# A change to a kernel

A Trainium2 kernel in raw Bass. Each change is traced through the code before it is run; then its result is given, and at the end why.

## The inputs

From the reference program:

~~~python
D_MODEL = 2048
BATCH = 1
SEQ = 256
DEPTH = 1
D_HGRN = D_MODEL // 2
HGRN_HEAD_DIM = 128
HGRN_HEADS = D_HGRN // HGRN_HEAD_DIM
D_CONV = D_MODEL - D_HGRN
D_MIX = D_HGRN + D_CONV
CONV_WIDTH = 3
CHUNK = 64
D_FF = -(-8 * D_MODEL // (3 * 256)) * 256
EPS = 1e-6
SPLIT_SIZES = (D_HGRN, D_HGRN, D_HGRN, D_HGRN, D_HGRN, D_CONV, D_CONV, D_CONV)
D_IN_PROJ = sum(SPLIT_SIZES)
SPLIT_OFFSETS = [int(o) for o in np.cumsum(SPLIT_SIZES)[:-1]]
N_HEADS_MLA = 8
Q_LORA_RANK = 512
KV_LORA_RANK = 512
QK_NOPE_DIM = 128
QK_ROPE_DIM = 64
QK_HEAD_DIM = QK_NOPE_DIM + QK_ROPE_DIM
V_HEAD_DIM = 128
MLA_WIDTH = N_HEADS_MLA * V_HEAD_DIM
N_HEADS_SB = 8
SB_HEAD_DIM = 128
SB_WIDTH = N_HEADS_SB * SB_HEAD_DIM
D_FF_2 = -(-8 * D_MODEL // (3 * 256)) * 256
D_IN = Q_LORA_RANK + KV_LORA_RANK + QK_ROPE_DIM + 3 * SB_WIDTH + 2 * D_MODEL
Q_BLOCK = 128
ROPE_THETA = 10000.0
_drawn_inputs = setup_inputs
def setup_inputs(seed=0):
    out = dict(first_inputs(seed))
    for name, value in second_inputs(seed + 1).items():
        if name != "x":
            out[name + "_2"] = value
    return out
def setup_inputs(seed=0):
    import zlib
    import numpy as np
    out = dict(_drawn_inputs(seed))
    spreads = {}
    factors = {'hgrn_norm_w': 6.934,
     'ffn_norm_w': 4.356,
     'final_norm_w': 2.677,
     'g_norm1_2': 7.138,
     'g_norm2_2': 4.209,
     'g_q_latent_2': 8.0,
     'g_kv_latent_2': 8.0,
     'g_q_head_2': 8.0,
     'g_k_head_2': 8.0}
    for name, (base, spread) in spreads.items():
        noise = np.random.default_rng([zlib.crc32(name.encode()), seed]).standard_normal(out[name].shape)
        drawn = base * np.exp(spread * noise) if base else spread * noise
        out[name] = __import__('jax').numpy.asarray(drawn.astype(out[name].dtype))
    for name, factor in factors.items():
        out[name] = (out[name] * factor).astype(out[name].dtype)
    return out
~~~

## The kernel

This version passes the check below. Parts that the changes do not touch are left out, as marked.

~~~python
from contextlib import ExitStack
import numpy as np
import concourse.bass as bass
from concourse import mybir
F32 = mybir.dt.float32
F32R = mybir.dt.float32r
U8 = mybir.dt.uint8
ALU = mybir.AluOpType
ACT = mybir.ActivationFunctionType
AX_X = mybir.AxisListType.X
ds = bass.ds
P = 128
S = 256
TT = S // P
D = 2048
KT = D // P
NB = 512
CK = 2
RING = 4
ADA_RING = 2
EPS = 1e-6
# ... lines 22 to 26 left out
GROUPS = HEADS // GH_HEADS
GW = GH_HEADS * P
LEVELS = 7
NOPE, ROPE, VD = 128, 64, 128
QH = NOPE + ROPE
LAT = 512
C_PE, C_SB, C_GA = 2 * LAT, 2 * LAT + ROPE, 2 * LAT + ROPE + 3 * DH
C_KV = HEADS * QH
TRI = 3 * P
ADA = 6 * D // NB
# ... lines 37 to 44 left out
    before = (r < t).astype(np.float32)
# ... lines 46 to 53 left out
    half = ROPE // 2
# ... lines 55 to 58 left out
def later(i):
    return not isinstance(i, int) or i > 0
class Count:
    def __init__(self, eng, sem):
        self.eng, self.sem, self.n, self.shift = eng, sem, 0, 0
    def done(self, ins):
        ins.then_inc(self.sem, 1)
        self.n += 1
        self.eng.wait_ge(self.sem, self.n + self.shift)
    def enter(self, i, first, per):
        self.shift, self.start, self.per = (i - first) * per, self.n, per
    def leave(self, rounds):
        assert self.n - self.start == self.per, (self.n - self.start, self.per)
        self.n, self.shift = self.start + self.per * rounds, 0
def build_program(nc, a, out):
    V, A, T = nc.vector, nc.scalar, nc.tensor
    with ExitStack() as ctx:
        def sb(name, shape, dt=F32, stack=ctx):
            return stack.enter_context(nc.sbuf_tensor(name, shape, dt))
        def sem(name):
            return ctx.enter_context(nc.semaphore(name))
        ada = sb("ada", [P, ADA * 4])
        raw = sb("raw", [P, RING, CK, NB])
        hi = sb("hi", [P, RING, CK, NB], F32R)
        lo = sb("lo", [P, RING, CK, NB], F32R)
        op_hi = sb("op_hi", [P, KT, S], F32R)
        op_lo = sb("op_lo", [P, KT, S], F32R)
# ... lines 86 to 101 left out
        small = sb("small", [P, 6, 32])
        mod = sb("mod", [P, KT])
        ident = plain[:, 0:P]
        after = plain[:, P:2 * P]
# ... lines 106 to 112 stand in the diff
            op2_hi = sb("op2_hi", [P, 4, S], F32R, stack=use)
            op2_gap = sb("op2_gap", [P, 7 * 8 * P], stack=use)
# ... lines 115 to 125 left out
            xw2 = sb("xw2", [P, TT, D], stack=use)
# ... lines 127 to 137 left out
            xn = sb("xn", [P, TT, D], stack=use)
            stage = sb("stage", [P, 2, CK, S], stack=use)
# ... lines 140 to 143 left out
            gt_row = sb("gt_row", [P, D], stack=use)
# ... lines 145 to 162 left out
                gt_tmp = sb("gt_tmp", [P, TT, NB], stack=inner)
            f_g = sb("f_g", [P, TT, NB], stack=use)
            f_a = sb("f_a", [P, TT, NB], stack=use)
            f_hi = sb("f_hi", [P, 2, CK, S], F32R, stack=use)
            f_lo = sb("f_lo", [P, 2, CK, S], F32R, stack=use)
# ... lines 168 to 198 left out
        with ExitStack() as use:
            acc = use.enter_context(nc.psum_tensor("acc", [P, 2, TT, NB], F32))
            tp = use.enter_context(nc.psum_tensor("tp", [P, 2, NB], F32))
            aux = use.enter_context(nc.psum_tensor("aux", [P, 2, NB], F32))
# ... lines 203 to 210 left out
        hi_ready, lo_ready = sem("hi_ready"), sem("lo_ready")
        chunk_used = sem("chunk_used")
# ... lines 213 to 217 left out
        sq_done, var_ready, root_ready, norm_ready = sem("squares_done"), sem("variance_ready"), sem("root_ready"), sem("norm_ready")
        tp_ready, stage_ready, op_ready = sem("transposed"), sem("stage_ready"), sem("operand_ready")
        s_out = sem("out_stored")
# ... lines 221 to 228 stand in the diff
        w_ada = chunks(a["w_ada_2"][0])
        CH, BL = {}, {}
# ... lines 231 to 237 left out
        OG = {}
# ... lines 239 to 242 left out
        def sp_chunk(sp, c, i, per, src, n=NB):
            if c >= RING or later(i):
                sp.wait_ge(lo_ready, i * per + c - RING + 1)
            sp.dma_start(raw[:, c % RING, :, 0:n], src).then_inc(raw_ready[c % RING], 16)
        def act_chunk(act, c, i, per, n=NB):
            k = c % RING
            act.wait_ge(raw_ready[k], i * (per // RING * 16) + 16 * (c // RING) + 16)
            if c >= RING or later(i):
                act.wait_ge(chunk_used, i * per + c - RING + 1)
            A.activation(hi[:, k, :, 0:n], raw[:, k, :, 0:n], ACT.Copy).then_inc(hi_ready, 1)
        def dve_chunk(dve, c, i, per, n=NB):
            k = c % RING
            dve.wait_ge(hi_ready, i * per + c + 1)
            V.tensor_tensor(lo[:, k, :, 0:n], raw[:, k, :, 0:n], hi[:, k, :, 0:n].bitcast(F32),
                            ALU.subtract).then_inc(lo_ready, 1)
        def pe_chunk(pe, c, i, per, into, kt, first, last, n=NB, left=(op_hi, op_lo), half=None, late=None):
            k = c % RING
            pe.wait_ge(lo_ready, i * per + c + 1)
            for t in range(TT):
                for kk in range(CK):
                    if late is not None and t == 0 and kk == 1:
                        pe.wait_ge(op_ready, late)
                    lh, ll = (o[:, kt + kk, t * P:(t + 1) * P] for o in left)
                    dst = into[:, t, 0:n]
                    T.matmul(dst, lh, hi[:, k, kk, 0:n], start=first and kk == 0, stop=False)
                    T.matmul(dst, lh, lo[:, k, kk, 0:n], start=False, stop=False)
                    mm = T.matmul(dst, ll, hi[:, k, kk, 0:n], start=False, stop=last and kk == CK - 1)
# ... lines 270 to 275 stand in the diff
        def turns(eng, n, body):
            body(0)
# ... lines 278 to 285 left out
        def sp_pairs(sp, name, n, src, also=None):
            def pair(i):
                for m in range(2):
                    for k in range(8):
                        sp_chunk(sp, CH[name] + 8 * m + k, i, 16, src(i, m, k))
# ... lines 291 to 297 stand in the diff
                if k == 0:
# ... lines 299 to 306 stand in the diff
            def pair(i):
# ... lines 308 to 322 left out
        def block_done(eng, name, i, m, parts=8):
            eng.wait_ge(chunk_used, i * (2 * parts) + CH[name] + parts * (m + 1))
        def norm_squares_only(act, n, t, src=None, into=None):
# ... lines 326 to 338 left out
        def norm_begin(dve, cd, n):
            dve.wait_ge(sq_done, TT * (n + 1))
            ss, v, r = (small[:, j, 0:TT] for j in (0, 1, 2))
            cd.done(V.tensor_scalar(v, ss, 1.0 / D, EPS, ALU.mult, ALU.add))
            V.reciprocal(r, v).then_inc(var_ready, 1)
        def norm_end(dve, cd, n):
            v, y, tmp = (small[:, j, 0:TT] for j in (1, 3, 4))
            dve.wait_ge(root_ready, n + 1)
            cd.done(V.tensor_tensor(tmp, y, y, ALU.mult))
# ... lines 348 to 383 stand in the diff
                G = g0 + g
                if G >= 2:
                    pe.wait_ge(stage_ready, CK * (G - 1))
# ... lines 387 to 392 left out
        def act_operand(act, g0, n, scale, bias=None, only=None):
            for g in range(n) if only is None else only:
# ... lines 395 to 398 left out
                for kk in range(CK):
                    m = CK * g + kk
                    A.activation(stage[:, G % 2, kk], tp[:, G % 2, kk * S:(kk + 1) * S], ACT.Identity,
                                 scale=scale(m) if scale else 1.0, bias=bias(m) if bias else 0.0).then_inc(stage_ready, 1)
        def dve_operand_by_tile(dve, cd, G, kt):
            for kk in range(CK):
                dve.wait_ge(stage_ready, CK * G + kk + 1)
# ... lines 406 to 411 stand in the diff
                dve.wait_ge(stage_ready, CK * (G + 1))
                cd.done(V.tensor_copy(op_hi[:, kt:kt + CK], stage[:, G % 2]))
                V.tensor_tensor(op_lo[:, kt:kt + CK], stage[:, G % 2], op_hi[:, kt:kt + CK].bitcast(F32),
                                ALU.subtract).then_inc(op_ready, 1)
        def pe_fed(pe, op, n, src):
            pe_operand(pe, OG[op], n, src, only=range(min(2, n)))
            def feed(k):
                if 0 < k and k + 1 < n:
                    pe_operand(pe, OG[op], n, src, only=[k + 1])
                if k < n:
                    pe.wait_ge(op_ready, OG[op] + k + 1)
            return feed
        s_table = sem("tables_loaded")
        def pe_busy(pe, n, width):
            for _ in range(n):
# ... lines 427 to 437 stand in the diff
                        dst = tp[:, G % 2, kk * S + t * P:kk * S + (t + 1) * P]
                        ins = T.transpose(dst, xn[:, t, c:c + P], ident)
# ... lines 440 to 452 stand in the diff
            return lambda k: act_operand(act, OG[op], n, scale, bias, only=[k]) if k < n else None
# ... lines 454 to 513 left out
        def dve_ada_at(dve, cd, n, ring, before=True):
# ... lines 515 to 520 left out
        def pe_ada_at(pe, n, before=True):
# ... lines 522 to 528 left out
        REC = (((4 * DH, ACT.Silu), (DH + NB, ACT.Copy), (2 * DH + NB, ACT.Copy)),
# ... lines 530 to 761 left out
            A.activation(small[:, 3, 0:4], small[:, 2, 0:4], ACT.Sqrt).then_inc(h_sem["root"], 1)
# ... lines 763 to 871 left out
            dve.wait_ge(h_sem["root"], g + 1)
# ... lines 873 to 1054 left out
        LEFT = (((op2_hi, op2_lo), 0), ((op2_hi, op2_lo), 2)) + tuple(((op_hi, op_lo), kt) for kt in (0, 2, 4, 6, 12, 14))
# ... lines 1056 to 1199 left out
        AHEAD = 3
        def act_ahead(act, name, ks):
            for k in ks:
                act_chunk(act, CH[name] + k, 0, 16)
        def dve_ahead(dve, name, ks):
            for k in ks:
                dve_chunk(dve, CH[name] + k, 0, 16)
        def act_gu(act, n, feed, roots=None):
            name, f = f"gu{n}", ff[n]
            p0 = BL[name] % 2
            def pair(i):
                for c, (m, k) in enumerate(pair_order(i)):
                    if m == 0 and not later(i):
                        feed(k)
                    if n == 1 or later(i) or c >= AHEAD:
                        act_chunk(act, CH[name] + c, i, 16)
                    if roots and not later(i):
                        if c in (8, 9):
                            norm_squares_only(act, roots, c - 8)
                        if c == 10:
                            norm_root(act, roots)
                    if c == (9 if later(i) else 13):
                        act.wait_ge(chunk_used, CH[name] + i * 16 + (8 if later(i) else 8 + TOGETHER))
                        if later(i):
                            act.wait_ge(f["ev"], i * 16)
                        elif roots:
                            act.wait_ge(norm_ready, TT * (roots + 1))
                        if roots:
                            for t in range(TT):
                                ins = A.activation(f_g[:, t], acc[:, p0, t], ACT.Silu, scale=small[:, 3, t:t + 1])
                        else:
                            ins = A.activation(f_g[:], acc[:, p0], ACT.Silu)
                        ins.then_inc(f["g"], 1)
                        act.wait_ge(f["g"], i + 1)
                        act.sem_inc(acc_free[p0])
                    if 0 <= c - 3 < TURN and later(i):
                        act_turn(act, n, i - 1, c - 3)
            turns(act, 11, pair)
# ... lines 1238 to 1255 left out
        def dve_gu(dve, cd, n, feed, roots=None, begun=None):
# ... lines 1257 to 1259 left out
            def pair(i, with_ada):
                if with_ada and not isinstance(i, int):
                    cd.enter(i, 1, 9)
                for c, (m, k) in enumerate(pair_order(i)):
# ... lines 1264 to 1279 left out
                    if with_ada:
                        ada_at(i, c)
# ... lines 1282 to 1288 stand in the diff
            gu_turns(dve, n, pair)
        def pe_gu(pe, n, feed):
            name = f"gu{n}"
            def at(with_ada):
                def f(i, k):
# ... lines 1294 to 1296 left out
                        pe_ada(pe, ADA - 1, 0)
                    elif n == 2 and isinstance(i, int) and k == 5:
# ... lines 1299 to 1311 stand in the diff
        def pe_row(pe, n, base):
            pe.wait_ge(ada_kept, base // 4 + 4)
            T.transpose(aux[0:KT, 0, 0:P], ada[:, base:base + KT], ident).then_inc(row_turned, 1)
# ... lines 1315 to 1317 left out
        def pool_row_out(pool, n):
            pool.wait_ge(row_kept, n + 1)
            pool.dma_start(gate_rows[n].rearrange("(k p) -> k p", p=P), gt_row[0:KT, 0:P]).then_inc(row_out, 16)
        def pool_row_in(pool, n):
            pool.wait_ge(row_out, 16 * n + 16)
# ... lines 1323 to 1332 stand in the diff
        def act_dn(act, n):
            f, c0 = ff[n], CH[f"dn{n}"]
            for j in range(STEPS):
                q, kc = dn_at(j)
                if j >= 2:
                    act.wait_ge(chunk_used, c0 + 2 * j - 2)
# ... lines 1339 to 1365 stand in the diff
                        dve_turn(dve, n, 10)
                    if j == 22:
                        readout(0, m)
                if n == 1 and j == 1:
                    dve_ada_keep(dve, A_DN1 - 1, 0)
                s = j - 2
                if n == 1 and s >= 0:
                    if s < DN1_ADA:
                        dve_ada(dve, cd, A_DN1 + s // 8, 0, s % 8, ada_ring2)
                    if s >= 8 and s % 8 == 1:
                        dve_ada_keep(dve, A_DN1 + s // 8 - 1, 0)
                if n == 1 and j == 23:
                    dve_eps_row(cd)
                if n == 1 and j == 24:
                    dve_modulation(dve, cd, 16, C_GN1, 8)
                if n == 1 and j in (32, 36):
                    t = (j - 32) // 4
                    dve.wait_ge(s_row, 16)
                    dve.wait_ge(x_added, 2)
                    dve.wait_ge(chunk_used, c0 + 2 * (30, 34)[t])
                    V.tensor_tensor(xw2[:, t, 0:HALF], x[:, t, 0:HALF], wrow[:, 0:HALF], ALU.mult).then_inc(xw_ready, 1)
# ... lines 1387 to 1392 stand in the diff
            cd.done(V.scalar_tensor_tensor(out=mod[:], in0=ada[:, base:base + KT], scalar=1.0, in1=cols[:, gain:gain + KT], op0=ALU.add, op1=ALU.mult))
        def pe_dn(pe, n, lo_done):
            f, c0, b = ff[n], CH[f"dn{n}"], BL[f"dn{n}"]
# ... lines 1396 to 1412 stand in the diff
        def readout_dn1(dve):
            def f(q, m):
# ... lines 1415 to 1423 left out
                for t in range(TT):
# ... lines 1425 to 1430 left out
                    V.tensor_tensor(xw2[:, t, c], x[:, t, c], wrow[:, c], ALU.mult).then_inc(xw_ready, 1)
                dve.sem_inc(acc_free[p])
            return f
        def act_norm_first(act):
            c2, c3 = slice(2 * NB, 3 * NB), slice(3 * NB, D)
# ... lines 1436 to 1475 stand in the diff
        def all_tiles(ring, c):
            return ring[:, c % RING].rearrange("p a (b n) -> p (a b) n", n=ROPE)
        C2 = CH["in2"]
        G_UP, G_SB, G_GATE, G_PP, G_OUT, G_END = (CH[n] - C2 for n in ("up", "in2b", "in2c", "pp", "out2", "gu2"))
# ... lines 1480 to 1555 left out
        added, tail = sem("added"), sem("last_scaled")
# ... lines 1557 to 1636 left out
        def act_stick(act, g, at):
# ... lines 1638 to 1659 left out
            if at == 14:
                act.wait_ge(sk["o"], g + 1)
                A.activation(y_b[:, 2 * g:2 * g + 2, :], aux[:, :, 0:S], ACT.Copy).then_inc(sk["op"], 1)
        def act_second(act):
# ... lines 1664 to 1673 stand in the diff
                        act_read2(act, n, proj[:, :, n * LAT:(n + 1) * LAT], ACT.Copy)
# ... lines 1675 to 1725 left out
                for b in range(3):
# ... lines 1727 to 1733 stand in the diff
                dve.wait_ge(m_load, 2 * 16)
                cd.done(V.tensor_copy(small[:, 4, 0:TT], m_pos[:]))
# ... lines 1736 to 1755 left out
                    V.tensor_scalar(c, c, small[:, 3, 2 * l + t:2 * l + t + 1], None, ALU.mult).then_inc(lt["ready"], 1)
# ... lines 1757 to 1798 left out
        def dve_stick(dve, cd, g, at):
# ... lines 1800 to 1808 left out
            if at == 11:
                dve.wait_ge(sk["b"], g + 1)
                dve.wait_ge(sk["tail"], g + 1)
                V.tensor_tensor(s_b[:], s_b[:], tp[:, :, 0:TRI], ALU.subtract).then_inc(sk["w"], 1)
            if at == 12:
                dve.wait_ge(sk["e"], g + 1)
# ... lines 1815 to 1829 stand in the diff
                if G == 11:
# ... lines 1831 to 1875 left out
                    dve.sem_inc(ml["root"])
# ... lines 1877 to 1892 left out
                if n is not None and 24 <= n < 32:
# ... lines 1894 to 1898 left out
                    if half:
                        dve.wait_ge(acc_free[p], freed2(n))
                        dve.wait_ge(acc_free[bank2(n - 1)], freed2(n - 1))
                        V.tensor_tensor(gate_cols(j), gate_cols(j), mine, ALU.add).then_inc(gated, 1)
# ... lines 1903 to 1905 left out
                if G_OUT + 1 <= G < G_OUT + 5:
# ... lines 1907 to 1915 stand in the diff
            if j < 2:
                pe.wait_ge(stage_ready, CK * (OG["h2"] + 8))
# ... lines 1918 to 2024 left out
        def pe_second(pe, h2):
            n = 0
            for G in range(G_END):
                c, into = C2 + G, acc[:, bank2(n)]
                if G == 0 or G - 1 in ENDS:
                    pe_acc_wait(pe, B2 + n, 0, 2)
                if G < 8:
                    h2(G)
                if G == 16:
# ... lines 2034 to 2040 stand in the diff
                    pe.wait_ge(lt["split"], kt // 2 + 1)
                    pe_chunk(pe, c, 0, 4, into, kt, k == 0, k == 1, left=(lat_hi, lat_lo))
# ... lines 2043 to 2045 left out
                elif G < G_OUT:
# ... lines 2047 to 2050 left out
                    else:
                        pe.wait_ge(yb_split, k + 1)
                        pe_chunk(pe, c, 0, 4, into, HEADS + CK * k, k == 0, k == 3)
                else:
# ... lines 2055 to 2061 stand in the diff
                    pe_latent(pe, G - 16)
                if G == 21:
# ... lines 2064 to 2080 left out
        dn_lo = {1: sem("dn1_lo"), 2: sem("dn2_lo")}
        block = ctx.enter_context(nc.Block())
        @block.sync
        def _(sp):
# ... lines 2085 to 2089 left out
            sp_dn(sp, 1, w_dn)
            sp_second(sp)
# ... lines 2092 to 2103 stand in the diff
            act_in1(act)
            act_rec(act)
            act_out1(act)
            feed = act_fed(act, "ffn1", 8, col(C_FFN))
            def ffn1_feed(k):
                if k == 4:
                    wait_free(act, "out1")
                feed(k)
            act_gu(act, 1, ffn1_feed, 1)
# ... lines 2113 to 2124 stand in the diff
            cd = Count(dve, s_dve)
            dve_start(dve)
            dve_in1(dve, cd)
            dve_rec(dve, cd)
            last = dve_out1(dve, cd)
# ... lines 2130 to 2136 stand in the diff
                    p = (BL[name] + m) % 2
                    whole = lambda: block_done(dve, name, i, m) if name == "out2" else dn_done(dve, name, i, m)
                    if name == "out2":
                        dve.wait_ge(x1_ready, TT)
                    dve.wait_ge(row_in, 16 if name == "out2" else 32)
                    c = slice(j * NB, (j + 1) * NB)
# ... lines 2143 to 2158 stand in the diff
                    V.tensor_tensor(x[:, :, c], x[:, :, c], gt_tmp[:], ALU.add).then_inc(added, 1)
                    dve.wait_ge(added, q0 + j + 1)
# ... lines 2161 to 2176 stand in the diff
            pe_in1(pe)
            pe_rec(pe)
# ... lines 2179 to 2218 left out
~~~

## The check

Each version is built for the chip and then run in the instruction-level simulator with its race detector on. The run must end, and the outputs must be finite and agree with the reference within bounds. A version can fail by a data race, a semaphore race, a deadlock, NaN or inf, wrong values, a read of memory that it has not written, or a refusal by the build. The simulator fills memory that was never written with NaN and refuses most reads of bytes that still belong to an earlier tile.

## Change 1, to the kernel above

~~~diff
--- before.py
+++ after.py
@@ -106,7 +106,7 @@
         ones = plain[:, 2 * P:3 * P]
         sbmask = plain[:, 3 * P:6 * P]
         quarters = plain[:, 6 * P:7 * P]
-        parts = sb("parts", [P, 2, TT, 4])
+        parts = sb("parts", [P, TT, 8])
         ada_part = sb("ada_part", [P, 16])
         align = sb("align", [P, 32])
         with ExitStack() as use:
@@ -221,8 +221,10 @@
         s_row = sem("row_loaded")
         x_added, xw_ready, part_done = sem("x_block_added"), sem("weighted"), sem("part_squares")
         first_tile, last_square = sem("first_tile_done"), sem("last_square")
-        norm_scaled = sem("norm_scaled_piece")
+        norm_rooted = sem("norm_rooted")
         op_half = sem("operand_first_tile_ready")
+        norm_scaled = [sem(f"norm_scaled_piece_tile{t}") for t in range(TT)]
+        seam_hi, seam_lo = sem("seam_operand_high"), sem("seam_operand_low")
         def chunks(w):
             return w.rearrange("(c k p) n -> c p k n", p=P, k=CK)
         w_in, w_out, w_gu, w_dn = (chunks(a[n][0]) for n in ("w_in", "w_out", "w_gate_up", "w_down"))
@@ -270,6 +272,37 @@
                 if t == 0 and half is not None:
                     mm.then_inc(half, 1)
             mm.then_inc(chunk_used, 1)
+        def pe_last_two(pe, c, into, lefts):
+            def products(t, j, last):
+                k = (c + j) % RING
+                (h, l), kt = lefts[j]
+                for kk in range(CK):
+                    lh, ll = (o[:, kt + kk, t * P:(t + 1) * P] for o in (h, l))
+                    dst = into[:, t]
+                    T.matmul(dst, lh, hi[:, k, kk], start=False, stop=False)
+                    T.matmul(dst, lh, lo[:, k, kk], start=False, stop=False)
+                    mm = T.matmul(dst, ll, hi[:, k, kk], start=False, stop=last and kk == CK - 1)
+                return mm
+            pe.wait_ge(lo_ready, c + 1)
+            products(0, 0, False)
+            pe.wait_ge(lo_ready, c + 2)
+            products(0, 1, True).then_inc(first_tile, 1)
+            products(1, 0, False).then_inc(chunk_used, 1)
+            products(1, 1, True).then_inc(chunk_used, 1)
+        def pe_seam_chunk(pe, c, i, per, into, n, G):
+            k = c % RING
+            pe.wait_ge(lo_ready, i * per + c + 1)
+            for kk in range(CK):
+                pe.wait_ge(seam_hi, CK * (n - 1) + kk + 1)
+                for t in range(TT):
+                    lh = op_hi[:, kk, t * P:(t + 1) * P]
+                    T.matmul(into[:, t], lh, hi[:, k, kk], start=kk == 0, stop=False)
+                    T.matmul(into[:, t], lh, lo[:, k, kk], start=False, stop=False)
+            for kk in range(CK):
+                pe.wait_ge(*((seam_lo, n) if kk == 0 else (op_ready, G + 1)))
+                for t in range(TT):
+                    mm = T.matmul(into[:, t], op_lo[:, kk, t * P:(t + 1) * P], hi[:, k, kk], start=False, stop=False)
+            mm.then_inc(chunk_used, 1)
         def pe_acc_wait(pe, b, i, per):
             if b >= 2 or later(i):
                 pe.wait_ge(acc_free[b % 2], i * (per // 2) + b // 2)
@@ -291,7 +324,7 @@
                         if also:
                             also(i, 8 * m + k)
             turns(sp, n, pair)
-        def pe_pair(pe, name, i, at=None, parts=8, kt0=0, feed=None, late=None):
+        def pe_pair(pe, name, i, at=None, parts=8, kt0=0, feed=None, seam=None):
             order = pair_order(i) if feed else [(m, k) for m in range(2) for k in range(parts)]
             for c, (m, k) in enumerate(order):
                 b = BL[name] + m
@@ -299,8 +332,10 @@
                     pe_acc_wait(pe, b, i, 2)
                 if feed and m == 0 and not later(i):
                     feed(k)
-                pe_chunk(pe, CH[name] + c, i, 2 * parts, acc[:, b % 2], kt0 + CK * k, k == 0, k == parts - 1,
-                         late=late if c == 0 and not later(i) else None)
+                if seam and c == 0 and not later(i):
+                    pe_seam_chunk(pe, CH[name], 0, 2 * parts, acc[:, b % 2], *seam)
+                else:
+                    pe_chunk(pe, CH[name] + c, i, 2 * parts, acc[:, b % 2], kt0 + CK * k, k == 0, k == parts - 1)
                 if at:
                     at(i, c)
         def split_pairs(eng, chunk, name, n, readout, parts=8, at=None, feed=None):
@@ -348,36 +383,43 @@
             cd.done(V.scalar_tensor_tensor(out=tmp, in0=v, scalar=-0.5, in1=tmp, op0=ALU.mult, op1=ALU.mult))
             cd.done(V.scalar_tensor_tensor(out=y, in0=tmp, scalar=1.5, in1=y, op0=ALU.add, op1=ALU.mult))
         HALF = D // 2
-        def part_squares(act, src, kind, t, j, c, junk, n):
-            A.activation(junk[:, 0:c.stop - c.start], src[:, t, c], ACT.Square, accum_out=parts[:, kind, t, j:j + 1]).then_inc(part_done, 1)
+        def part_squares(act, src, t, j, c, junk, n, scale=1.0):
+            A.activation(junk[:, 0:c.stop - c.start], src[:, t, c], ACT.Square, scale=scale, accum_out=parts[:, t, j:j + 1]).then_inc(part_done, 1)
             act.wait_ge(part_done, n)
         def root_table(act):
             A.activation(small[:, 4, 31:32], cols[:, 0:1], ACT.Sqrt)
-        def act_norm_root(act, n, w):
+        def act_norm_root(act, n, r, scale, eps):
             act.wait_ge(var_ready, n)
-            A.activation(small[:, 3, 0:w], small[:, 2, 0:w], ACT.Sqrt).then_inc(root_ready, 1)
-        def dve_norm_root(dve, cd, n, w):
-            v, r, y, tmp = (small[:, j, 0:w] for j in (1, 2, 3, 4))
-            V.reciprocal(r, v).then_inc(var_ready, 1)
+            A.activation(small[:, 2, r], small[:, 0, r], ACT.Sqrt, scale=scale, bias=eps).then_inc(root_ready, 1)
+        def dve_norm_sum(dve, r, columns):
+            V.tensor_reduce(small[:, 0, r], parts[:, :, columns], AX_X, ALU.add).then_inc(var_ready, 1)
+        def dve_norm_root(dve, cd, n, r, scale, eps):
+            ss, v, root, y, tmp = (small[:, j, r] for j in range(5))
+            dve.wait_ge(var_ready, n)
+            cd.done(V.tensor_scalar(v, ss, -0.5 * scale, -0.5 * eps, ALU.mult, ALU.add))
             dve.wait_ge(root_ready, n)
+            cd.done(V.reciprocal(y, root))
             cd.done(V.tensor_tensor(tmp, y, y, ALU.mult))
-            cd.done(V.scalar_tensor_tensor(out=tmp, in0=v, scalar=-0.5, in1=tmp, op0=ALU.mult, op1=ALU.mult))
-            cd.done(V.scalar_tensor_tensor(out=y, in0=tmp, scalar=1.5, in1=y, op0=ALU.add, op1=ALU.mult))
+            cd.done(V.tensor_tensor(tmp, v, tmp, ALU.mult))
+            V.scalar_tensor_tensor(out=y, in0=tmp, scalar=1.5, in1=y, op0=ALU.add, op1=ALU.mult).then_inc(norm_rooted, 1)
+            dve.wait_ge(norm_rooted, n - 2)
         SPREAD = (0, CK * P, 2 * CK * P, 4 * CK * P, D)
         def spread_of(g):
             return max(j for j in range(4) if SPREAD[j] <= g * CK * P)
         def dve_norm_spread(dve, src, js):
             for j in js:
                 c = slice(SPREAD[j], SPREAD[j + 1])
-                for t in range(TT):
-                    V.tensor_scalar(xn[:, t, c], src[:, t, c], small[:, 3, t:t + 1], None, ALU.mult).then_inc(norm_scaled, 1)
-        def dve_second_steps(dve, name, src):
+                V.tensor_scalar(xn[:, 0, c], src[:, 0, c], small[:, 3, 0:1], None, ALU.mult).then_inc(norm_scaled[0], 1)
+        def act_norm_spread(act, src, js):
+            for j in js:
+                c = slice(SPREAD[j], SPREAD[j + 1])
+                A.activation(xn[:, 1, c], src[:, 1, c], ACT.Copy, scale=small[:, 3, 1:2]).then_inc(norm_scaled[1], 1)
+        def dve_second_steps(dve, name, src, chunk_at):
             def after(g):
-                if g == 0:
-                    dve_norm_spread(dve, src, [2])
+                if g < 2:
+                    dve_norm_spread(dve, src, [g + 2])
+                if g == chunk_at:
                     dve_chunk(dve, CH[name] + 2, 0, 16)
-                if g == 1:
-                    dve_norm_spread(dve, src, [3])
             return after
         def pe_operand(pe, g0, n, src, only=None):
             for g in range(n) if only is None else only:
@@ -406,6 +448,18 @@
                 cd.done(V.tensor_copy(op_hi[:, kt + kk], stage[:, G % 2, kk]))
                 V.tensor_tensor(op_lo[:, kt + kk], stage[:, G % 2, kk], op_hi[:, kt + kk].bitcast(F32),
                                 ALU.subtract).then_inc(op_ready if kk == CK - 1 else op_half, 1)
+        def act_seam_operand(act, G, shift):
+            act.wait_ge(tp_ready, G + 1)
+            for dst, ready in ((op_hi, seam_hi), (stage[:, G % 2], stage_ready)):
+                for kk in range(CK):
+                    A.activation(dst[:, kk], tp[:, G % 2, kk * S:(kk + 1) * S], ACT.Identity,
+                                 scale=mod[:, kk:kk + 1], bias=ada[:, shift + kk:shift + kk + 1]).then_inc(ready, 1)
+        def dve_seam_operand(dve, n, G):
+            dve.wait_ge(seam_hi, CK * n)
+            for kk in range(CK):
+                dve.wait_ge(stage_ready, CK * G + kk + 1)
+                V.tensor_tensor(op_lo[:, kk], stage[:, G % 2, kk], op_hi[:, kk].bitcast(F32),
+                                ALU.subtract).then_inc(op_ready if kk == CK - 1 else seam_lo, 1)
         def dve_operand(dve, cd, g0, n, kt0, only=None):
             for g in range(n) if only is None else only:
                 G, kt = g0 + g, kt0 + CK * g
@@ -427,11 +481,12 @@
                 T.matmul(aux[:, 0, 0:width], ident, plain[:, 0:width], start=True, stop=True)
         def pe_normed(pe, op, n):
             pe.wait_ge(s_table, 2 * 16)
-            pe_busy(pe, 5, NB)
+            pe_busy(pe, 3, NB)
             def operand(g):
                 G = OG[op] + g
                 pe.wait_ge(stage_ready, CK * (G - 1))
-                pe.wait_ge(norm_scaled, TT * (4 * (n - 1) + spread_of(g) + 1))
+                for t in range(TT):
+                    pe.wait_ge(norm_scaled[t], 4 * (n - 1) + spread_of(g) + 1)
                 for kk in range(CK):
                     for t in range(TT):
                         c = (CK * g + kk) * P
@@ -440,13 +495,10 @@
                 ins.then_inc(tp_ready, 1)
             operand(0)
             operand(1)
-            pe_busy(pe, 1, NB)
             def feed(k):
                 if 0 < k < 7:
                     operand(k + 1)
-                if k == 0:
-                    pe.wait_ge(op_half, n + 1)
-                elif k < 8:
+                if 0 < k < 8:
                     pe.wait_ge(op_ready, OG[op] + k + 1)
             return feed
         def act_fed(act, op, n, scale, bias=None):
@@ -1282,7 +1334,7 @@
                     elif n == 2 and isinstance(i, int) and c == 2:
                         dve_ada_keep(dve, ADA - 1, 0)
                     elif n == 2 and isinstance(i, int) and c == 6:
-                        dve.wait_ge(added, 5)
+                        dve.wait_ge(added, 6)
                         dve_row(dve, 1)
                 if with_ada and not isinstance(i, int):
                     cd.leave(10 if n == 1 else 3)
@@ -1299,13 +1351,19 @@
                         pe_row(pe, 1, 80)
                 return f
             gu_turns(pe, n, lambda i, with_ada: pe_pair(pe, name, i, at(with_ada), feed=feed,
-                                                                late=OG["ffn2"] + 1 if n == 2 else None))
+                                                                seam=(2, OG["ffn2"]) if n == 2 else None))
             if n == 1:
                 pe_ada(pe, A_DN1 - 1, 0)
         STEPS = 44
         DN1_ADA = 5 * 8
         def dn_at(j):
             return j // 22, j % 22
+        def dn_chunks(j):
+            if j < STEPS - 2:
+                return [(2 * j + m, j, m) for m in range(2)]
+            if j == STEPS - 2:
+                return [(2 * j, j, 0)]
+            return [(2 * j - 1, j, 0), (2 * j, j - 1, 1), (2 * j + 1, j, 1)]
         row_out, row_in = sem("gate_row_stored"), sem("gate_row_spread")
         row_turned, row_kept = sem("gate_row_transposed"), sem("gate_row_kept")
         gate_rows = nc.dram_tensor("gate_rows", (2, D), F32, kind="Internal").ap()
@@ -1323,10 +1381,10 @@
             pool.dma_start(gt_row[:], gate_rows[n].unsqueeze(0).to_broadcast([P, D])).then_inc(row_in, 16)
         def sp_dn(sp, n, w):
             for j in range(STEPS):
-                q, kc = dn_at(j)
-                for m in range(2):
+                for c, step, m in dn_chunks(j):
+                    q, kc = dn_at(step)
                     c0 = (2 * q + m) * NB
-                    sp_chunk(sp, CH[f"dn{n}"] + 2 * j + m, 0, 4, w[kc][:, :, c0:c0 + NB])
+                    sp_chunk(sp, CH[f"dn{n}"] + c, 0, 4, w[kc][:, :, c0:c0 + NB])
                 s = j - 2
                 if n == 1 and 0 <= s < DN1_ADA:
                     sp_ada(sp, A_DN1 + s // 8, 0, s % 8, ada_ring2)
@@ -1339,27 +1397,27 @@
                 if q == 0 and kc % 2 == 0:
                     act.wait_ge(f["ev"], 8 * (kc + 2))
                 A.activation(f_hi[:, j % 2], hid[:, 2 * kc:2 * kc + 2, :], ACT.Copy).then_inc(f["sp"], 1)
-                for m in range(2):
-                    act_chunk(act, c0 + 2 * j + m, 0, 4)
+                for c, _, m in dn_chunks(j):
+                    act_chunk(act, c0 + c, 0, 4)
                     if m == 0 and 0 <= j - 2 < TURN:
                         act_turn(act, n, 10, j - 2)
                 if n == 1 and j in (34, 35):
                     if j == 34:
                         root_table(act)
                         act.wait_ge(x_added, 2)
-                    part_squares(act, x, 0, j - 34, 0, slice(0, HALF), xn[:, 0], 1 + j - 34)
+                    part_squares(act, x, j - 34, 0, slice(0, HALF), xn[:, 0], 1 + j - 34, ROOT_EPS)
                 if n == 1 and j in (36, 38):
                     t = (j - 36) // 2
                     act.wait_ge(xw_ready, t + 1)
-                    part_squares(act, xw2, 1, t, 0, slice(0, HALF), xn[:, 0], 3 + t)
+                    part_squares(act, xw2, t, 3, slice(0, HALF), xn[:, 0], 3 + t)
         def dve_dn(dve, cd, n, lo_done, readout, roots=None):
             f, c0 = ff[n], CH[f"dn{n}"]
             for j in range(STEPS):
                 q, kc = dn_at(j)
                 dve.wait_ge(f["sp"], j + 1)
                 V.tensor_tensor(f_lo[:, j % 2], hid[:, 2 * kc:2 * kc + 2, :], f_hi[:, j % 2].bitcast(F32), ALU.subtract).then_inc(lo_done, 1)
-                for m in range(2):
-                    dve_chunk(dve, c0 + 2 * j + m, 0, 4)
+                for c, _, m in dn_chunks(j):
+                    dve_chunk(dve, c0 + c, 0, 4)
                     if j == 1 and m == 0:
                         dve_product(dve, n, 10, roots)
                     if j == 1 and m == 1:
@@ -1387,6 +1445,8 @@
             if n == 1:
                 dve_ahead(dve, "in2", range(1))
             readout(1, 0)
+            if n == 1:
+                dve_ahead(dve, "in2", range(1, 2))
             readout(1, 1)
         def dve_modulation(dve, cd, base, gain, kept):
             dve.wait_ge(ada_kept, kept)
@@ -1396,17 +1456,25 @@
             for j in range(STEPS):
                 q, kc = dn_at(j)
                 pe.wait_ge(lo_done, j + 1)
-                for m in range(2):
+                for c, step, m in dn_chunks(j):
                     if kc == 0:
                         pe_acc_wait(pe, b + 2 * q + m, 0, 2)
-                    pe_chunk(pe, c0 + 2 * j + m, 0, 4, acc[:, (b + m) % 2], 0, kc == 0, kc == 21, left=(f_hi[:, j % 2], f_lo[:, j % 2]),
+                    if j == STEPS - 1 and m == 1:
+                        continue
+                    pe_chunk(pe, c0 + c, 0, 4, acc[:, (b + m) % 2], 0, kc == 0, kc == 21, left=(f_hi[:, step % 2], f_lo[:, step % 2]),
                              half=first_tile if j == STEPS - 1 else None)
+                if j == STEPS - 1:
+                    pe_last_two(pe, c0 + 2 * j, acc[:, (b + 1) % 2], [((f_hi[:, step % 2], f_lo[:, step % 2]), 0) for step in (j - 1, j)])
                 s = j - 2
                 if n == 1 and 0 <= s < DN1_ADA and s % 8 == 7:
                     pe_ada(pe, A_DN1 + s // 8, 0)
         def dn_done(dve, name, q, m):
-            dve.wait_ge(chunk_used, CH[name] + 44 * q + 43 + m)
+            dve.wait_ge(chunk_used, CH[name] + 44 * q + 43 + m - (q == 1 and m == 0))
         EPS_ROW = small[:, 5, 12:16]
+        ROOT_EPS = EPS ** 0.5
+        EPS_FIRST, EPS_SECOND = EPS_ROW[:, 0:1], EPS_ROW[:, TT:TT + 1]
+        H3 = (slice(3 * NB, 3 * NB + NB // 2), slice(3 * NB + NB // 2, D))
+        HB = (slice(0, NB // 2), slice(NB // 2, NB))
         def dve_eps_row(cd):
             cd.done(V.memset(EPS_ROW[:, 0:TT], EPS * EPS))
             cd.done(V.memset(EPS_ROW[:, TT:2 * TT], EPS))
@@ -1436,40 +1504,45 @@
             junk = xn[:, 0]
             for t in range(TT):
                 act.wait_ge(x_added, 3 + t)
-                part_squares(act, x, 0, t, 1, c2, junk, 5 + 2 * t)
+                part_squares(act, x, t, 1, c2, junk, 5 + 2 * t, ROOT_EPS)
                 act.wait_ge(xw_ready, 3 + t)
-                part_squares(act, xw2, 1, t, 1, c2, junk, 6 + 2 * t)
+                part_squares(act, xw2, t, 4, c2, junk, 6 + 2 * t)
             act.wait_ge(x_added, 5)
-            part_squares(act, x, 0, 0, 2, c3, junk, 9)
+            part_squares(act, x, 0, 2, c3, junk, 9, ROOT_EPS)
             act.wait_ge(xw_ready, 5)
-            part_squares(act, xw2, 1, 0, 2, c3, junk, 10)
+            part_squares(act, xw2, 0, 5, c3, junk, 10)
             act.wait_ge(x_added, 6)
-            part_squares(act, x, 0, 1, 2, c3, junk, 11)
-            act_norm_root(act, 3, 4)
+            part_squares(act, x, 1, 2, c3, junk, 11, ROOT_EPS)
+            act_norm_root(act, 3, slice(0, TT), 1.0 / D, EPS_FIRST)
+            act.wait_ge(norm_rooted, 1)
+            act_norm_spread(act, xw2, (0, 1))
         def dve_norm_first(dve, cd):
             dve.wait_ge(xw_ready, 6)
             w = xw2[:, 1, 3 * NB:]
             V.scalar_tensor_tensor(out=xn[:, 1, 0:NB], in0=w, scalar=1.0, in1=w, op0=ALU.mult, op1=ALU.mult,
-                                   accum_out=parts[:, 1, 1, 2:3]).then_inc(last_square, 1)
+                                   accum_out=parts[:, 1, 5:6]).then_inc(last_square, 1)
             dve.wait_ge(last_square, 1)
             dve.wait_ge(part_done, 11)
-            ss, w, v = small[:, 0], small[:, 0, 0:4], small[:, 1, 0:4]
-            cd.done(V.tensor_reduce(ss[:, 2:6], parts[:, :, :, 0:3].rearrange("p k t j -> p (k t) j"), AX_X, ALU.add))
-            cd.done(V.scalar_tensor_tensor(out=ss[:, 0:2], in0=ss[:, 2:4], scalar=EPS, in1=ss[:, 4:6], op0=ALU.mult, op1=ALU.add))
-            cd.done(V.scalar_tensor_tensor(out=v, in0=w, scalar=1.0 / D, in1=EPS_ROW, op0=ALU.mult, op1=ALU.add))
-            dve_norm_root(dve, cd, 3, 4)
+            dve_norm_sum(dve, slice(0, TT), slice(0, 6))
+            dve_norm_root(dve, cd, 3, slice(0, TT), 1.0 / D, EPS * EPS)
             dve_norm_spread(dve, xw2, (0, 1))
         def act_norm_second(act):
-            for t in range(TT):
-                act.wait_ge(added, 4 + t)
-                part_squares(act, x, 0, t, 3, slice(3 * NB, D), xn[:, 1], 18 + t)
-            act_norm_root(act, 4, TT)
+            act.wait_ge(added, 4)
+            part_squares(act, x, 0, 3, slice(3 * NB, D), xn[:, 1], 18)
+            act.wait_ge(added, 5)
+            part_squares(act, x, 1, 3, H3[0], xn[:, 1], 19)
+            act_norm_root(act, 5, slice(0, TT), 1.0 / D, EPS_SECOND)
+            act.wait_ge(norm_rooted, 3)
+            act_norm_spread(act, x, (0, 1))
         def dve_norm_second(dve, cd):
+            dve.wait_ge(added, 6)
+            w = x[:, 1, H3[1]]
+            V.scalar_tensor_tensor(out=xn[:, 0, HALF:HALF + NB // 2], in0=w, scalar=1.0, in1=w, op0=ALU.mult, op1=ALU.mult,
+                                   accum_out=parts[:, 1, 4:5]).then_inc(last_square, 1)
+            dve.wait_ge(last_square, 2)
             dve.wait_ge(part_done, 11 + 8)
-            ss, v = small[:, 0, 0:TT], small[:, 1, 0:TT]
-            cd.done(V.tensor_reduce(ss, parts[:, 0], AX_X, ALU.add))
-            cd.done(V.tensor_scalar(v, ss, 1.0 / D, EPS, ALU.mult, ALU.add))
-            dve_norm_root(dve, cd, 4, TT)
+            dve_norm_sum(dve, slice(0, TT), slice(0, 5))
+            dve_norm_root(dve, cd, 5, slice(0, TT), 1.0 / D, EPS)
             dve_norm_spread(dve, x, (0, 1))
         w_in2, w_out2, w_gu2, w_dn2 = (chunks(a[n][0]) for n in ("w_in_2", "w_out_2", "w_ffn_in_2", "w_ffn_out_2"))
         w_uq, w_ukv, w_pa, w_pb = (chunks(a[n][0]) for n in ("w_uq_2", "w_ukv_2", "w_proj_mla_2", "w_proj_sb_2"))
@@ -1664,10 +1737,18 @@
             h2 = lambda g: act_operand(act, OG["h2"], 8, lambda m: mod[:, m:m + 1], lambda m: ada[:, m:m + 1], only=[g])
             merged = lambda g: act_operand(act, OG["merged"], 8, None, only=[g])
             for G in range(G_END):
-                if G < 8:
+                if G == 0:
+                    act_seam_operand(act, OG["h2"], 0)
+                elif G < 8:
                     h2(G)
+                if G == 1:
+                    act_norm_spread(act, xw2, (2,))
+                    act_ahead(act, "in2", range(2, AHEAD))
+                    act_norm_spread(act, xw2, (3,))
                 if G >= AHEAD:
                     act_chunk(act, C2 + G, 0, 4)
+                if G == 8:
+                    act_norm_root(act, 4, slice(TT, 2 * TT), 1.0 / (EPS * D), EPS_SECOND)
                 n = ENDS.get(G - 3)
                 if n is not None:
                     if n < 2:
@@ -1727,7 +1808,7 @@
                     if G == G_OUT + 8 * b + 11:
                         act.wait_ge(added, b + 1)
                         for t in range(TT):
-                            part_squares(act, x, 0, t, b, slice(b * NB, (b + 1) * NB), xn[:, 1], 12 + 2 * b + t)
+                            part_squares(act, x, t, b, slice(b * NB, (b + 1) * NB), xn[:, 1], 12 + 2 * b + t)
         def dve_angles(dve, cd, part):
             r, n, tmp = m_ang[:, 2], m_ang[:, 3], m_ang[:, 0]
             if part == 0:
@@ -1815,15 +1896,19 @@
                 V.tensor_tensor(s_b[:], s_b[:], heads_of(sbmask), ALU.mult).then_inc(sk["a"], 1)
         def dve_second(dve, cd, out_readout):
             merged = lambda g: dve_operand(dve, cd, OG["merged"], 8, 0, only=[g])
-            after = dve_second_steps(dve, "in2", xw2)
+            after = dve_second_steps(dve, "in2", xw2, 1)
             for G in range(G_END):
                 if G == 0:
-                    dve_operand_by_tile(dve, cd, OG["h2"], 0)
+                    dve_seam_operand(dve, 1, OG["h2"])
                 elif G < 8:
                     dve_operand(dve, cd, OG["h2"], 8, 0, only=[G])
                 after(G)
                 if G >= AHEAD:
                     dve_chunk(dve, C2 + G, 0, 4)
+                if G == 7:
+                    dve_norm_sum(dve, slice(TT, 2 * TT), slice(0, 3))
+                if G == 8:
+                    dve_norm_root(dve, cd, 4, slice(TT, 2 * TT), 1.0 / (EPS * D), EPS)
                 if G in (9, 10):
                     t = G - 9
                     V.tensor_scalar(x[:, t], xw2[:, t], small[:, 3, TT + t:TT + t + 1], None, ALU.mult).then_inc(x1_ready, 1)
@@ -1907,9 +1992,10 @@
                     merged(4 + G - (G_OUT + 1))
                 if G == G_OUT + 14:
                     dve_modulation(dve, cd, 64, C_GN2, 20)
+                    cd.done(V.memset(parts[:, 0, 4:5], 0.0))
                 if n is not None and 32 <= n:
                     out_readout((n - 32) // 2, n % 2)
-            dve_ahead(dve, "gu2", range(1))
+            dve_ahead(dve, "gu2", range(2))
             out_readout(1, 1)
         def pe_latent(pe, j):
             pe.wait_ge(lt["ready"], 2 * (j // 2) + 2)
@@ -2034,7 +2120,10 @@
                     pe_key_product(pe, c, B2 + n)
                 elif G < G_UP:
                     k = G % 8 if G < 16 else G - 17
-                    pe_chunk(pe, c, 0, 4, into, CK * k, k == 0, k == 7, late=OG["h2"] + 1 if G == 0 else None)
+                    if G == 0:
+                        pe_seam_chunk(pe, c, 0, 4, into, 1, OG["h2"])
+                    else:
+                        pe_chunk(pe, c, 0, 4, into, CK * k, k == 0, k == 7)
                 elif G < G_SB:
                     k = (G - G_UP) % 2
                     kt = CK * k + (0 if G - G_UP < 6 else 4)
@@ -2055,7 +2144,10 @@
                     k = (G - G_OUT) % 8
                     if G < G_OUT + 8:
                         pe.wait_ge(op_ready, OG["merged"] + k + 1)
-                    pe_chunk(pe, c, 0, 4, into, CK * k, k == 0, k == 7, half=first_tile if G == G_END - 1 else None)
+                    if G == G_END - 2:
+                        pe_last_two(pe, c, into, [((op_hi, op_lo), CK * (k + j)) for j in range(2)])
+                    elif G < G_END - 2:
+                        pe_chunk(pe, c, 0, 4, into, CK * k, k == 0, k == 7)
                 if G in ENDS:
                     n += 1
                 if 16 <= G < 16 + LG:
@@ -2092,12 +2184,12 @@
             sp_gu(sp, 2, w_gu2)
             sp_dn(sp, 2, w_dn2)
             for j in range(3):
-                sp.wait_ge(added, 5 + j + 1)
+                sp.wait_ge(added, 6 + j + 1)
                 sp.dma_start(out[0][:, j * NB:(j + 1) * NB].rearrange("(t p) n -> p t n", p=P), x[:, :, j * NB:(j + 1) * NB]).then_inc(s_out, 16)
-            for t in range(TT):
-                sp.wait_ge(added, 9 + t)
-                sp.dma_start(out[0][t * P:(t + 1) * P, 3 * NB:], x[:, t, 3 * NB:]).then_inc(s_out, 16)
-            sp.wait_ge(s_out, 80)
+            for i, (t, cx) in enumerate(((0, slice(3 * NB, D)), (1, H3[0]), (1, H3[1]))):
+                sp.wait_ge(added, 10 + i)
+                sp.dma_start(out[0][t * P:(t + 1) * P, cx], x[:, t, cx]).then_inc(s_out, 16)
+            sp.wait_ge(s_out, 96)
         @block.scalar
         def _(act):
             act_start(act)
@@ -2113,12 +2205,20 @@
             act_dn(act, 1)
             act_ahead(act, "in2", range(2))
             act_norm_first(act)
-            act_ahead(act, "in2", range(2, AHEAD))
             act_second(act)
             act_ahead(act, "gu2", range(2))
             act_norm_second(act)
-            act_ahead(act, "gu2", range(2, AHEAD))
-            act_gu(act, 2, act_fed(act, "ffn2", 8, lambda m: mod[:, m:m + 1], lambda m: ada[:, 48 + m:49 + m]))
+            ffn2 = act_fed(act, "ffn2", 8, lambda m: mod[:, m:m + 1], lambda m: ada[:, 48 + m:49 + m])
+            def ffn2_feed(k):
+                if k == 0:
+                    act_seam_operand(act, OG["ffn2"], 48)
+                else:
+                    ffn2(k)
+                if k < 2:
+                    act_norm_spread(act, x, (k + 2,))
+                if k == 0:
+                    act_ahead(act, "gu2", range(2, AHEAD))
+            act_gu(act, 2, ffn2_feed)
             act_dn(act, 2)
         @block.vector
         def _(dve):
@@ -2130,7 +2230,6 @@
             dve_gu(dve, cd, 1, dve_fed(dve, cd, "ffn1", 8), 1, last)
             dve_dn(dve, cd, 1, dn_lo[1], readout_dn1(dve), 1)
             dve_norm_first(dve, cd)
-            dve_ahead(dve, "in2", range(1, 2))
             def readout2(name, q0):
                 def f(i, m):
                     j = 2 * i + m
@@ -2143,16 +2242,16 @@
                     if j < 3:
                         whole()
                     if j == 3:
-                        for t in range(TT):
-                            if t == 0:
+                        for i, (t, cx, ca) in enumerate([(0, c, slice(0, NB))] + [(1, H3[h], HB[h]) for h in range(2)]):
+                            if i == 0:
                                 dve.wait_ge(first_tile, 3 if name == "out2" else 5)
                             else:
                                 whole()
-                            V.tensor_tensor(gt_tmp[:, t], acc[:, p, t], gt_row[:, c], ALU.mult).then_inc(tail, 1)
-                            dve.wait_ge(tail, (0 if name == "out2" else TT) + t + 1)
-                            V.tensor_tensor(x[:, t, c], x[:, t, c], gt_tmp[:, t], ALU.add).then_inc(added, 1)
+                            V.tensor_tensor(gt_tmp[:, t, ca], acc[:, p, t, ca], gt_row[:, cx], ALU.mult).then_inc(tail, 1)
+                            dve.wait_ge(tail, (0 if name == "out2" else 3) + i + 1)
+                            V.tensor_tensor(x[:, t, cx], x[:, t, cx], gt_tmp[:, t, ca], ALU.add).then_inc(added, 1)
                         dve.sem_inc(acc_free[p])
-                        dve.wait_ge(added, q0 + j + TT)
+                        dve.wait_ge(added, q0 + j + 3)
                         return
                     V.tensor_tensor(gt_tmp[:], acc[:, p], gt_row[:, c].unsqueeze(1).to_broadcast([P, TT, NB]), ALU.mult).then_inc(acc_free[p], 1)
                     dve.wait_ge(acc_free[p], (BL[name] + j) // 2 + 1)
@@ -2161,16 +2260,15 @@
                 return f
             dve_second(dve, cd, readout2("out2", 0))
             dve_norm_second(dve, cd)
-            dve_ahead(dve, "gu2", range(1, 2))
-            after = dve_second_steps(dve, "gu2", x)
+            after = dve_second_steps(dve, "gu2", x, 0)
             def ffn2_feed(k):
                 if k == 0:
-                    dve_operand_by_tile(dve, cd, OG["ffn2"], 0)
+                    dve_seam_operand(dve, 2, OG["ffn2"])
                 elif k < 8:
                     dve_operand(dve, cd, OG["ffn2"], 8, 0, only=[k])
                 after(k)
             dve_gu(dve, cd, 2, ffn2_feed)
-            dve_dn(dve, cd, 2, dn_lo[2], readout2("dn2", 5))
+            dve_dn(dve, cd, 2, dn_lo[2], readout2("dn2", 6))
         @block.tensor
         def _(pe):
             pe_start(pe)
~~~

### Trace

1. The diff, hunk by hunk.
 - `parts` becomes `[P, TT, 8]`, still 16 floats.
 - New semaphores: `norm_rooted`, two `norm_scaled`, `seam_hi`, `seam_lo`.
 - `pe_last_two` runs the last two chunks tile by tile; `pe_seam_chunk` splits the first chunk of in2 and gu2; `pe_pair` takes `seam`.
 - The norm helpers are rewritten over `small` rows 0 to 4, and ACT now scales tile 1 of `xn`.
 - `act_seam_operand` and `dve_seam_operand` write `op_hi`, `stage` and `op_lo`.
 - `pe_normed` has fewer busy matmuls and no `op_half` wait.
 - `dn_chunks` reorders the last four down-projection chunks; `dn_done` moves.
 - In2 chunks 1 and 2 and gu2 chunks 1 and 2 are prepared at other points.
 - The last block is read out in three pieces, so `added`, `tail` and `s_out` counts move.

2. Does the reordered tail keep one numbering? `dn_chunks(42)` gives `(84,42,0)`; `dn_chunks(43)` gives `(85,43,0),(86,42,1),(87,43,1)`. SP, ACT and DVE all walk it, so slots and `raw_ready` counts stay in order. PE issues 84 and 85, skips 86 and 87 by `continue`, then calls `pe_last_two` at `c0 + 86` with steps 42 and 43. `kc` is 21 at j=43, so chunk 85 carries stop. The m=0 block ends at `chunk_used` 86, and `dn_done` gives 44+43+0-1 = 86; m=1 gives 88. For q=0 it gives 43 and 44, as chunks 42 and 43 need.

3. Are step 42's operands held long enough? ACT at j=43 waits `chunk_used` 84 and writes `f_hi[:, 1]`; step 42 sits in slot 0, which nothing rewrites within this call. `pe_last_two` increments `chunk_used` after `products(1, 0)`, when both tiles have used its first chunk, and again after everything. The Trainium skill says matmuls complete in program order, so each increment also covers tile 0.

4. The `first_tile` counts: dn1 gives 1 at chunk 85 (`half`) and 2 in `pe_last_two`; out2 gives 3; dn2 gives 4 and 5. The printed waits are 3 and 5. In out2, G_END-2 has k=6, so the operands start at 12 and 14, inside KT=16. G_END-1 issues no matmul but still passes the `ENDS` count.

5. `part_done` runs 1 to 4 in dn1, 5 to 11 in the first norm, 12 to 17 over three blocks, then 18 and 19; DVE waits 11 and 19. `var_ready` has 1 and 2 from `norm_begin`, then 3, 4, 5, matching the n arguments. `norm_rooted` reaches n-2 = 1, 2, 3; ACT waits 1 and 3.

6. Is the arithmetic the same? Columns 0 to 2 hold EPS·x² and 3 to 5 hold xw², so their sum over D plus EPS² is the old first variance. At G=7 columns 0 to 2 alone, times 1/(EPS·D), plus EPS, give the second. In `dve_norm_root`, v is -0.5(scale·ss+eps), y is 1/root, and y(1.5+v·y²) is the Newton step. Each read-after-write passes through `cd.done` or a semaphore.

7. The later norm sums columns 0:5. For tile 0, columns 0 to 3 are squares and column 4 is set by the new memset at G_OUT+14. For tile 1, column 3 covers `H3[0]` and column 4, written by DVE, covers `H3[1]`. Stale first-norm values are overwritten in every column read. ACT overwrites columns 0 to 2 from G_OUT+11, after chunks that DVE makes later than its G=7 reduction.

8. Could ACT change `small[:, 0, 2:4]` while DVE reads it at G=8? ACT can run ahead to about G=12. The printed latent scale uses column `2 * l + t`, so columns 2 and 3 would belong to the second latent, which ends much later; the lines writing the squares are left out. `EPS_SECOND` lives until the later norm; any other writer of row 5 is also unseen. Nothing printed overwrites columns 12 to 15.

9. Seam operand: does ACT overwrite something live without an `op_ready` wait? It waits `tp_ready` G+1. PE posts this after its earlier matmuls and after having waited for the previous operands' `op_ready`, so old `op_hi` readers and the DVE reader of `stage[:, G % 2]` are behind it. DVE waits `seam_hi` CK·n and `stage_ready`, then writes `op_lo`, whose old PE readers are behind the same chain. `seam_hi` reaches 2 and 4, `seam_lo` 1 and 2; PE's waits are 1, 2 then 3, 4, and 1 then 2.

10. In `pe_seam_chunk` only kk=0's first product per tile has start, and all three products follow for each kk. Its wait for `op_ready` G+1 also covers the later m=1, k=0 chunk of gu2. Tile 0 and tile 1 of `acc` are separate banks. `tp` has a bank per G%2, and PE reuses one only after `stage_ready` CK·(G-1), increments that follow ACT's `op_hi` reads.

11. Is there a cycle at the in2 start? PE transposes 0 and 1 need pieces 0 and 1, given right after the root. DVE adds piece 2 after the seam; ACT adds it at G=1 after operand 1, whose transpose already exists. PE's operand 2 needs only those. DVE chunk 2 needs ACT chunk 2, which waits only for old chunks, and PE wants it at G=2. No circle forms. For gu2, ACT gives piece 2 and chunk 2 in feed(0) and piece 3 in feed(1), before PE's operand 4 needs it. Gu2 chunks 0 and 1 need `chunk_used` only through G_END-3, so DVE preparing both before the last readout cannot block.

12. Scratch in `xn`: first-norm ACT junk is tile 0, and DVE waits `part_done` 11 before scaling it; DVE junk is tile 1, and ACT waits `norm_rooted`. Second norm: ACT junk is tile 1 and ACT scales that tile; DVE junk at tile 0, 1024:1280, precedes its own scaling, with `last_square` 2 waited. `norm_scaled[t]` gains four per norm, in piece order on one engine each.

13. Readout: out2 brings `added` to 3, then 4, 5, 6; dn2 to 9, then 10, 11, 12. SP waits 7, 8, 9 and 10 to 12; six stores make 96. `tail` goes 1 to 3 and 4 to 6. ACT reads `H3[0]` after 5, DVE `H3[1]` after 6, and `dve_row` now waits 6. The gt operands are all 256 wide where split.

14. Operand rules: ACT's Copy takes a `[P, 1]` scale, and Sqrt a `[P, 1]` bias; the Trainium skill gives scale and bias as immediates or per-partition pointers. No GpSimd or DMA access to PSUM is added.

15. No fault followed from the printed lines. The riskiest new access is ACT writing `op_hi` and `stage` ahead of PE and DVE; `act.wait_ge(tp_ready, G + 1)` closes it. What remains is hidden use of `small` row 5 and hidden counts in the dn1 readout. The forecast is a pass.

Verdict before the run: it passes the check (chance of passing: 82 in 100).

### Result

The version deadlocked.

~~~text
DeadlockException: Deadlock detected!
simulate(): machine quiescent with 15 timeline(s) still parked — deadlock:
  Core 0: DVE waits for PE, PE waits for DVE.
  The program has branches, so an instruction said to be still to come may never run.
  Core 0: DVE is stuck at I-8098 (TensorTensor, kernel.py:2250): chunk_used (Sem115) is 631 an
~~~

## Trying a fix

The message stops DVE at line 2250, the first product of a split last-block piece, with `chunk_used` at 631; the awaited count is cut off. The diff's loop `for i, (t, cx, ca) in enumerate(...)` rebinds `i`, the pair index that the lambda `whole` reads when called. The last block has pair index 1. Piece 0 waits on `first_tile`; piece 1 calls `whole()` with `i` equal to 1 by luck; piece 2 calls it with 2. `block_done` then asks for `2 * 16 + CH["out2"] + 16`, 16 beyond out2's end. PE cannot supply these: its gu2 seam chunk needs the norm that DVE starts after this readout. In dn2, `dn_done` with 2 likewise asks for 44 too many. Renaming the piece counter keeps `i` as the pair index and mends both calls. The store loop in `block.sync` has no such closure.

~~~diff
--- before.py
+++ after.py
@@ -2243,11 +2243,11 @@
                         whole()
                     if j == 3:
-                        for i, (t, cx, ca) in enumerate([(0, c, slice(0, NB))] + [(1, H3[h], HB[h]) for h in range(2)]):
-                            if i == 0:
+                        for piece, (t, cx, ca) in enumerate([(0, c, slice(0, NB))] + [(1, H3[h], HB[h]) for h in range(2)]):
+                            if piece == 0:
                                 dve.wait_ge(first_tile, 3 if name == "out2" else 5)
                             else:
                                 whole()
                             V.tensor_tensor(gt_tmp[:, t, ca], acc[:, p, t, ca], gt_row[:, cx], ALU.mult).then_inc(tail, 1)
-                            dve.wait_ge(tail, (0 if name == "out2" else 3) + i + 1)
+                            dve.wait_ge(tail, (0 if name == "out2" else 3) + piece + 1)
                             V.tensor_tensor(x[:, t, cx], x[:, t, cx], gt_tmp[:, t, ca], ALU.add).then_inc(added, 1)
                         dve.sem_inc(acc_free[p])
~~~

With `i` left at 1, both later pieces wait for the end of the block: `CH["out2"] + 32` in out2 and `CH["dn2"] + 88` in dn2, counts that `pe_last_two` reaches without further help from DVE. The `tail` counts stay 1 to 3 and 4 to 6. The patch adds no access or increment. The remaining risk is a fault after this readout, in the second norm, the gu2 seam or the final stores, which the deadlock kept from running. Chance of passing: 82 in 100.

The patched version passed the check.

The pass confirms that the renamed counter removes the deadlock and that the run hid no second fault that this check finds; the patched version was not run on a chip. The patch cures the fault and gives up nothing: the three pieces, their order and the `tail` counts stay as the change meant them. Binding the pair index in `whole` when the lambda is made would do as well. The dn2 wait for 44 too many was computed, not run.

## Why change 1 failed

The deciding rule is Python's late binding, and it stands in the code: a lambda reads a name of its enclosing function when it is called, not when it is made. Before the change the pieces were walked by `for t in range(TT)`, which left the pair index alone, so each call of `whole()` asked for the end of its own block. A chip would hang too, because the built program holds the unreachable wait.

The trace in hindsight. Step 13 went wrong. It checked "`tail` goes 1 to 3 and 4 to 6" and the `added` totals, but never evaluated `whole()` once per piece. It assumed that the readout still waited for the end of its own block. Its totals are therefore false for this version: in out2 `added` stops at 5 and `tail` at 2, because the third piece never starts.

Step 15's "No fault followed from the printed lines" was false as well. The signature `def f(i, m)`, the lambda, the new loop header and `block_done` are all printed, so the waits of the later pieces could be worked out before the run. The same step's forecast of a pass, and its claim that only hidden lines remained in doubt, fall with it.

Step 11's claim that no circle forms covered the in2 start and the gu2 chunk preparation, and not the readout that precedes `dve_norm_second`. Step 2 computed `dn_done` from its formula as if the argument q stayed at the block's value; for dn2's last piece it would be 2. The trace named no second fault, and the patched version showed none in the check.

To carry over. When a change binds a name, by a loop or by an assignment, in a function that also defines a lambda or a nested function, check whether the inner function reads that name from the outer one, and evaluate its result with the value current at each call.
